# A change to a kernel

A Trainium2 kernel in raw Bass. Each change is traced through the code before it is run; then its result is given, and at the end why.

## The inputs

From the reference program:

~~~python
D_MODEL = 1024
BATCH = 1
SEQ = 512
DEPTH = 2
DEC_BATCH = 8
DEC_SEQ = 8
PAST_LEN = 4096
PAGE_SIZE = 128
N_META = 16
H_RET = 4
DK_RET = 128
DV_RET = 128
H_HGRN = 4
DK_HGRN = 128
DV_HGRN = 128
D_RET = H_RET * DV_RET
D_HGRN = H_HGRN * DV_HGRN
D_IN_AB = 2 * H_RET * DK_RET + 2 * D_RET + 2 * H_HGRN * DK_HGRN + 2 * D_HGRN
D_MIX_AB = D_RET + D_HGRN
RET_CHUNK = 128
HGRN_CHUNK = 16
ROPE_BASE = 10000.0
D_RNN = 1024
N_LRU_BLOCKS = 8
LRU_BLOCK = D_RNN // N_LRU_BLOCKS
CONV_W_LRU = 4
LRU_C = 8.0
D_FF = 2816
CONV_W_FFN = 3
LN_EPS = 1e-5
DEEPNORM_ALPHA = (2.0 * DEPTH) ** 0.25
DEEPNORM_BETA = (8.0 * DEPTH) ** -0.25
kernel_name = 'hybrid_retention_hgrn2_rglru_convffn_step'
~~~

The reference program's inputs, by name, type and shape:

~~~text
x_prompt: float32 [1, 512, 1024]
x_sample: float32 [8, 8, 1024]
state_ret: float32 [8, 4, 128, 128]
state_hgrn: float32 [8, 4, 128, 128]
state_rglru_h: float32 [8, 1024]
state_rglru_conv: float32 [8, 3, 1024]
state_ffn_conv: float32 [2, 8, 2, 2816]
meta_tokens: float32 [16, 1024]
w_in_ab: float32 [1024, 4096]
w_out_ab: float32 [1024, 1024]
hgrn_lb_logits: float32 [3, 512]
hgrn_norm_w: float32 [128]
w_in_c: float32 [1024, 2048]
conv_w_c: float32 [4, 1024]
conv_b_c: float32 [1024]
w_gate_a: float32 [8, 128, 128]
b_gate_a: float32 [1024]
w_gate_x: float32 [8, 128, 128]
b_gate_x: float32 [1024]
lru_lambda: float32 [1024]
w_out_c: float32 [1024, 1024]
ln_mix_g: float32 [2, 1024]
ln_mix_b: float32 [2, 1024]
ln_ffn_g: float32 [2, 1024]
ln_ffn_b: float32 [2, 1024]
w_ffn_up: float32 [2, 1024, 5632]
ffn_conv_w: float32 [2, 3, 2816]
ffn_conv_b: float32 [2, 2816]
w_ffn_down: float32 [2, 2816, 1024]
~~~

## The kernel

This version passes the check below. Parts that the changes do not touch are left out, as marked.

~~~python
from contextlib import ExitStack
import numpy as np
import concourse.bass as bass
from concourse import mybir
F32 = mybir.dt.float32
F32R = mybir.dt.float32r
BF16 = mybir.dt.bfloat16
I8 = mybir.dt.int8
ALU = mybir.AluOpType
ACT = mybir.ActivationFunctionType
P = 128
D = 1024
KT = D // P
META, SEQ, NB, NS = 16, 512, 8, 8
NP = META + SEQ
T = NP + NB * NS
HT = T // 2
BLK = NP // P
TAIL = T - BLK * P
TP = NP - BLK * P
HEADS = 4
PAST = 4096
DFF = 2816
FT = DFF // P
GROUPS = [8, 8, 6]
ALPHA = float((2.0 * 2) ** 0.25)
EPS = 1e-5
LRU_C = 8.0
LEVELS = [1, 2, 4, 8, 16, 32, 64]
CW = 4
FW = 3
LU = CW - 1 + NP + NB * (NS + CW - 1)
FU = FW - 1 + NP + NB * (NS + FW - 1)
SCRW = 620
U_HEAD = 8
U_OUTAB = U_HEAD + 3 * 2 * HEADS
U_FFN0 = U_OUTAB + KT
N_FFN = 2 * FT + KT * len(GROUPS)
U_RNN = U_FFN0 + N_FFN
U_GBR = U_RNN + KT
U_OUTC = U_GBR + KT
U_FFN1 = U_OUTC + KT
U_ALL = U_FFN1 + N_FFN
O_HEAD = 4
O_OUTAB = O_HEAD + 3 * 2 * HEADS
O_FFN0 = O_OUTAB + KT
O_RNN = O_FFN0 + N_FFN
O_GBR = O_RNN + KT
O_OUTC = O_GBR + KT
O_FFN1 = O_OUTC + KT
def ffn_order():
    order, first = [], 0
    for g, n in enumerate(GROUPS):
        for j in range(first, first + n):
            order += [("u", j, g, first), ("v", j, g, first)]
        for m in range(KT):
            order.append(("d", m, g, first))
        first += n
    return order
FFN = ffn_order()
H_STAGES = [("start", -1, 1), ("sums", -1, 1), ("decays", -1, 1), ("keys", 0, 6), ("level1", 1, 0), ("level2", 1, 2), ("level3", 1, 5),
            ("level4", 1, 7), ("level5", 2, 1), ("level6", 2, 4), ("level7", 2, 6), ("last", 2, 7),
            ("output", 3, 1), ("moment", 3, 4), ("norm", 3, 4), ("mixed", 3, 4)]
R_STAGES = [("start", 0, 3), ("keys", 1, 0), ("last", 1, 1), ("output", 1, 3), ("moment", 2, 1),
            ("norm", 2, 1), ("mixed", 2, 1)]
TURNS = ["start", "moment", "sums", "norm", "decays", "mixed"]
def schedule():
# ... lines 68 to 80 left out
    return at
def unit_tiles(u):
    for base in (U_FFN0, U_FFN1):
        if base <= u < base + N_FFN and FFN[u - base][0] == "d":
            return GROUPS[FFN[u - base][2]]
    return KT
def layout(names):
    at, out = 0, {}
    for name, w in names:
        out[name] = (at, w)
        at += w
    return out, at
CONST, NCONST = layout([
# ... lines 94 to 97 left out
PARAM, NPARAM = layout([
# ... lines 99 to 103 left out
SMALL, NSMALL = layout([
# ... lines 105 to 107 left out
def constants():
    c = np.zeros((P, NCONST), np.float32)
    def put(name, a):
        at, w = CONST[name]
        c[:a.shape[0], at:at + w] = a
# ... lines 113 to 117 left out
    pos = np.concatenate([np.arange(NP), np.tile(PAST + np.arange(NS), NB)]).astype(np.float32)
# ... lines 119 to 129 left out
    for g in gamma:
# ... lines 131 to 135 left out
        wq.append(np.tile(np.concatenate([g ** (i + 1.0), g ** (off + 1.0)]), (P, 1)))
# ... lines 137 to 140 left out
        dec.append(np.tile([g ** float(P), g ** float(TP), g ** float(NS)], (P, 1)))
# ... lines 142 to 148 left out
def restarts():
    t = np.arange(T)
    rows = [np.where(t >= NP, (t - NP) % NS != 0, t % n != 0) for n in (TP, P)]
    return np.tile(np.concatenate(rows), (P, 1)).astype(np.float32)
def level_masks():
    i = np.arange(P)
    j = i[:, None]
    out = [(i[None, :] == j)]
    for s in LEVELS:
        out.append((i[None, :] // (2 * s) == j // (2 * s)) & (i[None, :] // s % 2 == 1) & (j // s % 2 == 0))
    return np.concatenate(out, 1).astype(np.float32)
def trunk(nc, xT, weights, gates, params, consts, tables, s_ret, s_hgrn, yT, ret_out, hgrn_out, small_out):
    with ExitStack() as ctx:
        def sb(name, shape, dt=F32):
            return ctx.enter_context(nc.sbuf_tensor(name, shape, dt))
        def sem(name):
            return ctx.enter_context(nc.semaphore(name))
        RAWS, SLOTS = 2, 3
        raw = sb("raw", [P, RAWS, KT * P])
        whi = sb("whi", [P, SLOTS, KT * P], F32R)
        wlo = sb("wlo", [P, SLOTS, KT * P], F32R)
# ... lines 170 to 174 left out
        Y = sb("Y", [P, KT, T])
        S = sb("S", [P, 10, SCRW])
        V = sb("V", [P, 2, BLK + 1, HEADS * P])
        KV = sb("KV", [P, BLK + 1 + NB, P])
# ... lines 179 to 181 left out
        C = sb("C", [P, NCONST])
        W = sb("W", [P, NPARAM])
        M = sb("M", [P, (1 + len(LEVELS)) * P], I8)
# ... lines 185 to 188 left out
        NM = (1 + len(LEVELS)) * P
        wide = S[:].rearrange("p a b -> p (a b)")[:, 0:NM + 2 * T]
        GW = V[:].rearrange("p a b c -> p (a b c)")[:, 0:2 * D]
        PS = ctx.enter_context(nc.psum_tensor("PS", [P, 8, 512], F32))
        acc = [PS[:, 0:2, :], PS[:, 2:4, :]]
        SC = PS[:, 4:6, :].rearrange("p a b -> p (a b)")
        OT = PS[:, 6:8, :].rearrange("p a b -> p (a b)")
        side = [SC, OT]
        def const(name, a=0, b=None, rows=P):
            at, w = CONST[name]
            return C[0:rows, at + a:at + (w if b is None else b)]
        def par(name, i, n=1):
            at, _ = PARAM[name]
            return W[:, at + i:at + i + n]
        def out_small(name, i, n):
            at, _ = SMALL[name]
            return small[:, at + i:at + i + n]
        def halves(row):
            return row.rearrange("p (a b) -> p a b", a=2)
        def batches(row, b=NB):
            return row.rearrange("p (b s) -> p b s", b=b)
        w_raw = [sem(f"weights_loaded{i}") for i in range(RAWS)]
        w_hi, w_lo = sem("weights_hi"), sem("weights_lo")
        full = [sem("acc0_full"), sem("acc1_full")]
        free = [sem("acc0_free"), sem("acc1_free")]
# ... lines 214 to 242 left out
        def steps(eng, chain):
            count = {}
            def done(ins, signal=None, value=None):
                s = chain if signal is None else signal
                count[id(s)] = count.get(id(s), 0) + 1
                ins.then_inc(s, 1)
                eng.wait_ge(s, value or count[id(s)])
            return done
        def slot_used(eng, u):
            if u < U_HEAD:
                eng.wait_ge(v_tail, u + 1)
            else:
                o = output_of(u)
                eng.wait_ge(full[o % 2], o // 2 + 1)
        def is_h(n):
            return n % 2 == 0
        R_SG, R_HQ, R_HG = 0, 1, 2
        R_K, R_KS, R_Q, R_QS, R_RG = 3, 4, 5, 6, 7
        (T0, T1, B16, B128, E1, KW, QW, Z0, Z1, AT) = range(10)
        ZR = (Z1, Z0, KW)
        def s(i, a=0, b=T):
            return S[:, i, a:b]
        @block.sync
        def _(sp):
            x_tiles = xT.rearrange("(k p) t -> p k t", p=P)
            for i in range(KT // 2):
                sp.dma_start(Y[:, 2 * i:2 * i + 2, :], x_tiles[:, 2 * i:2 * i + 2, :]).then_inc(x_loaded[i], 16)
                if i < RAWS:
                    sp.dma_start(raw[:, i, :], weights[i, :, :]).then_inc(w_raw[i], 16)
            for u in range(RAWS, U_ALL):
                if u == U_HEAD - 2:
                    sp.dma_start(W[:], params).then_inc(loaded, 16)
                    sp.dma_start(wide, tables).then_inc(loaded, 16)
                    sp.dma_start(C[:], consts).then_inc(loaded, 16)
                n = unit_tiles(u) * P
                sp.wait_ge(w_lo, u - RAWS + 1)
                sp.dma_start(raw[:, u % RAWS, 0:n], weights[u, :, 0:n]).then_inc(w_raw[u % RAWS], 16)
                if u == U_FFN0:
                    sp.wait_ge(mix_lo, 2 * HEADS)
                    sp.dma_start(GW, gates).then_inc(gw_loaded, 16)
# ... lines 283 to 285 left out
            sp.dma_start(small_out, small).then_inc(y_out, 16)
            sp.wait_ge(y_out, 16 * KT + 16)
        @block.gpsimd
        def _(pool):
            def load_states(n):
                src = (s_hgrn if is_h(n) else s_ret)[:, n // 2, :, :].rearrange("b d v -> d b v")
                pool.dma_start(S0[:, n % 2, :, :], src).then_inc(st_in[n % 2], 16)
            def store_states(n):
                pool.wait_ge(mix_lo, n + 1)
                dst = hgrn_out if is_h(n) else ret_out
                pool.dma_start(dst[1:1 + NB, n // 2, :, :].rearrange("b d v -> d b v"),
                               S0[:, n % 2, :, :]).then_inc(st_out, 16)
                pool.dma_start(dst[0, n // 2, :, :], Sc[:, BLK + 1, :]).then_inc(st_out, 16)
            load_states(0)
            load_states(1)
            for u in range(U_ALL):
                n = unit_tiles(u) * P
                pool.wait_ge(w_hi, u + 1)
                pool.tensor_tensor(wlo[:, u % SLOTS, 0:n], raw[:, u % RAWS, 0:n],
                                   whi[:, u % SLOTS, 0:n].bitcast(F32), ALU.subtract).then_inc(w_lo, 1)
                head, part = divmod(u - U_HEAD, 3)
                if 2 <= head < 2 * HEADS + 2 and part == 1:
                    store_states(head - 2)
                if 2 <= head < 2 * HEADS and part == 2:
                    pool.wait_ge(st_out, 32 * (head - 1))
                    load_states(head)
            pool.wait_ge(st_out, 32 * 2 * HEADS)
        @block.tensor
        def _(pe):
            def products(dst, wh, wl, h, lo, first, last):
                pe.matmul(dst, wh, h, start=first, stop=False)
                pe.matmul(dst, wh, lo, start=False, stop=False)
                return pe.matmul(dst, wl, h, start=False, stop=last)
            def gemm(u, o, hi, lo, k_ready=None, k0=0, both=False, side=None):
                n = unit_tiles(u)
                for k in range(n):
                    if k_ready:
                        pe.wait_ge(k_ready, k0 + k + 1)
                    cols = slice(k * P, k * P + P)
                    for i in range(2 if both else 1):
                        a = acc[(o + i) % 2]
                        slot = (u + i) % SLOTS
                        if k == 0:
                            pe.wait_ge(w_lo, u + i + 1)
                            if o + i >= 2:
                                pe.wait_ge(free[(o + i) % 2], (o + i) // 2)
                        for half in range(2):
                            t = slice(half * HT, half * HT + HT)
                            mm = products(a[:, half, 0:HT], whi[:, slot, cols], wlo[:, slot, cols],
                                          hi[:, k, t], lo[:, k, t], k == 0, k == n - 1)
                        if k == n - 1:
# ... lines 337 to 339 left out
            def values(which):
                for part in range(4):
                    u = 4 * which + part
                    pe.wait_ge(w_lo, u + 1)
                    if which == 0:
                        pe.wait_ge(x_lo, 2 * part + 2)
# ... lines 346 to 349 left out
                    for k in range(2 * part, 2 * part + 2):
                        cols = slice((k % 2) * 4 * P, (k % 2 + 1) * 4 * P)
                        for b in range(BLK + 1):
                            n = P if b < BLK else TAIL
                            dst = PS[0:n, b, :]
                            tok = slice(b * P, b * P + n)
                            pe.matmul(dst, xhi[:, k, tok], whi[:, u % SLOTS, cols], start=(k == 0), stop=False)
                            pe.matmul(dst, xlo[:, k, tok], whi[:, u % SLOTS, cols], start=False, stop=False)
                            mm = pe.matmul(dst, xhi[:, k, tok], wlo[:, u % SLOTS, cols], start=False,
                                           stop=(k == KT - 1))
                    mm.then_inc(v_tail, 1)
# ... lines 361 to 364 left out
            def turn_keys(n):
                pe.wait_ge(kw_ok, n + 1)
                if n:
                    pe.wait_ge(mixn, n)
                for b in range(BLK + 1):
                    w = P if b < BLK else TAIL
                    mm = pe.transpose(SC[0:w, b * P:b * P + P], s(KW, b * P, b * P + w), const("ident"))
                mm.then_inc(kt_ps, 1)
            def scores(z_left, z_right, buf, width):
                for b in range(BLK + 1):
                    w = min(P, width - b * P)
                    if w > 0:
                        mm = pe.matmul(side[buf][0:w, b * P:b * P + w], s(z_left, b * P, b * P + w),
                                       s(z_right, b * P, b * P + w), start=True, stop=True)
                mm.then_inc(sc_ps, 1)
            def level(n, i):
                buf = 1 - i % 2
                if i == 0:
                    pe.wait_ge(z_ok, 8 * (n // 2) + 1)
                    q = Y[:, R_HQ, :]
                    for b in range(BLK + 1):
                        w = P if b < BLK else TAIL
                        mm = pe.matmul(side[buf][0:w, b * P:b * P + w], s(T1, b * P, b * P + w),
                                       q[:, b * P:b * P + w], start=True, stop=True)
                    mm.then_inc(sc_ps, 1)
                    return
# ... lines 391 to 397 left out
            def steps_of_states(n):
                which = 0 if is_h(n) else 1
                h = n // 2
                v = V[:, which, :, h * P:h * P + P]
                pe.wait_ge(at_ok, score_count(n + 1))
                pe.wait_ge(kt_ok, n + 1)
                for b in range(BLK + 1):
                    w = P if b < BLK else TP
                    mm = pe.matmul(SC[:, b * P:b * P + P], kT[0:w, b, :], v[0:w, b, :], start=True, stop=True)
                mm.then_inc(ds_ps, 1)
            def outputs(n):
# ... lines 409 to 411 left out
                for b in range(BLK):
                    cols = slice(b * P, b * P + P)
                    mm = pe.matmul(OT[:, cols], v[:, b, :], s(AT, b * P, b * P + P), start=True, stop=(b == 0))
                    if b == 1:
                        pe.wait_ge(sc_ok, n + 1)
                    if b:
                        mm = pe.matmul(OT[:, cols], Sc[:, b, :], s(QW, b * P, b * P + P), start=False, stop=True)
                a = BLK * P
                pe.matmul(OT[:, a:NP], Sc[:, BLK, :], s(QW, a, NP), start=True, stop=False)
                pe.wait_ge(st_in[n % 2], 16 * (n // 2 + 1))
                for b in range(NB):
                    c = NP + NS * b
                    pe.matmul(OT[:, c:c + NS], S0[:, n % 2, b, :], s(QW, c, c + NS), start=False, stop=False)
                pe.matmul(OT[:, a:T], v[0:TAIL, BLK, :], S[0:TAIL, AT, a:T], start=False, stop=True).then_inc(o_ps, 1)
            def sample_steps(n):
                pe.wait_ge(o_sb, n + 1)
                if is_h(n):
                    pe.wait_ge(o_sq, n + 1)
                pe.wait_ge(vx_ok, n + 1)
                for c in range(2):
                    mm = pe.matmul(OT[:, 512 * c:512 * c + 512], kT[0:TAIL, BLK, :],
                                   VX[0:TAIL, 4 * c:4 * c + 4, :].rearrange("p b v -> p (b v)"), start=True, stop=True)
                mm.then_inc(dx_ps, 1)
            def mean_of(row):
                for half in range(2):
                    mm = pe.matmul(PS[:, 4 + half, 0:HT], const("mean_h"), s(row, half * HT, half * HT + HT),
                                   start=True, stop=True)
                mm.then_inc(st_ps, 1)
            def head_side(u, k):
                for name, n in at_stage.get((u, k), []):
                    if name == "keys":
                        turn_keys(n)
                        if is_h(n):
                            level(n, 0)
                        else:
                            for b in range(BLK + 1):
                                w = P if b < BLK else TAIL
                                mm = pe.matmul(OT[0:w, b * P:b * P + w], s(KW, b * P, b * P + w),
                                               s(T0, b * P, b * P + w), start=True, stop=True)
                            mm.then_inc(sc_ps, 1)
                    elif name.startswith("level"):
                        level(n, int(name[5:]))
                    elif name == "output":
                        steps_of_states(n)
                        outputs(n)
                        sample_steps(n)
                        if not is_h(n):
                            mean_of(Z0)
                    elif name == "moment":
                        pe.wait_ge(o_sq, n + 1)
                        mean_of(Z1)
            def layer_norm_moments(ln):
                pe.wait_ge(sums, ln + 1)
                for i in range(2):
                    for half in range(2):
                        mm = pe.matmul(PS[:, 4 + 2 * i + half, 0:HT], const("mean_d"),
                                       s(Z0 + i, half * HT, half * HT + HT), start=True, stop=True)
                mm.then_inc(ln_ps, 1)
            def ffn(layer):
                ub, ob = (U_FFN0, O_FFN0) if layer == 0 else (U_FFN1, O_FFN1)
                for i, (kind, j, g, first) in enumerate(FFN):
                    if kind == "d":
                        gemm(ub + i, ob + i, hhi, hlo, h_lo, (FT + KT) * layer + first)
                    elif i == 0:
                        gemm(ub, ob, xhi, xlo, x_lo, KT * (1 + 2 * layer), both=True)
                    elif i > 1:
                        gemm(ub + i, ob + i, xhi, xlo)
                layer_norm_moments(2 * layer + 1)
# ... lines 480 to 513 left out
        def _(act):
            done = steps(act, act_s)
            def wait_full(o):
                act.wait_ge(full[o % 2], o // 2 + 1)
            def weights_hi(u):
                if u >= U_ALL:
                    return
                n = unit_tiles(u) * P
                act.wait_ge(w_raw[u % RAWS], 16 * (u // RAWS + 1))
                if u >= SLOTS:
                    slot_used(act, u - SLOTS)
                act.activation(whi[:, u % SLOTS, 0:n], raw[:, u % RAWS, 0:n], ACT.Copy).then_inc(w_hi, 1)
            def evac_values(which):
                for b in range(2):
                    wait_full(2 * which + b)
                    done(act.activation(V[:, which, 2 * b:2 * b + 2, :], acc[b], ACT.Copy), free[b], which + 1)
                done(act.activation(V[0:TAIL, which, BLK, :], PS[0:TAIL, BLK, :], ACT.Copy), v_ready)
# ... lines 531 to 547 left out
            def log_of_f(n):
                if is_h(n):
                    act.wait_ge(f_ok, n // 2 + 1)
                    done(act.activation(s(T0), s(T0), ACT.Ln), logf)
            def decays(n):
                act.wait_ge(b_ok, n // 2 + 1)
                done(act.activation(s(E1), s(B128), ACT.Exp))
                done(act.activation(s(KW), s(KW), ACT.Exp), eb)
            def level(n, i):
                sz = LEVELS[i - 1]
                w = level_width(sz)
                act.wait_ge(diff, 7 * (n // 2) + i)
                z = s(ZR[i % 3], 0, w).rearrange("p (n a b) -> p n a b", a=2, b=sz)
                done(act.activation(z[:, :, 0, :], z[:, :, 0, :], ACT.Exp, scale=-1.0))
                done(act.activation(z[:, :, 1, :], z[:, :, 1, :], ACT.Exp), dec)
            def keys(n):
                act.wait_ge(kt_ps, n + 1)
                src = SC[:, 0:BLK * P].rearrange("p (b d) -> p b d", b=BLK)
                tail = SC[0:TAIL, BLK * P:BLK * P + P]
                if is_h(n):
                    done(act.activation(kT[:, 0:BLK, :], src, ACT.Copy))
                    done(act.activation(kT[0:TAIL, BLK, :], tail, ACT.Copy), kt_ok)
                else:
                    h = n // 2
                    done(act.activation(kT[:, 0:BLK, :], src, ACT.Identity, scale=const("wk", 2 * h, 2 * h + 1)))
                    done(act.activation(kT[0:TAIL, BLK, :], tail, ACT.Identity,
                                        scale=const("wk", 2 * h + 1, 2 * h + 2, TAIL)), kt_ok)
            def output(n):
                act.wait_ge(o_ps, n + 1)
                done(act.activation(s(Z0), OT[:, 0:T], ACT.Copy), o_sb)
                if is_h(n):
                    done(act.activation(s(Z1), OT[:, 0:T], ACT.Square), o_sq)
                else:
                    act.wait_ge(cen, n // 2 + 1)
                    done(act.activation(s(Z1), s(Z0), ACT.Square), o_sq)
            def root(n):
                act.wait_ge(st_ps, moment_count(n + 1))
                done(act.activation(halves(s(Z1)), PS[:, 4:6, 0:HT], ACT.Ln, bias=const("eps")))
                done(act.activation(s(Z1), s(Z1), ACT.Exp, scale=-0.5), rstd)
            def mixed(n):
                act.wait_ge(mixn, n + 1)
                done(act.activation(hhi[:, n, :], s(Z0), ACT.Copy), mix_hi)
            def head_side(u, k):
                for name, n in at_stage.get((u, k), []):
                    if name == "start":
                        log_of_f(n)
                    elif name == "keys":
                        keys(n)
                        if is_h(n):
                            level(n, 1)
                    elif name.startswith("level"):
                        if int(name[5:]) < len(LEVELS):
                            level(n, int(name[5:]) + 1)
                    elif name == "output":
                        output(n)
                    elif name == "moment":
                        root(n)
                    elif name == "sums":
                        decays(n)
                    elif name == "mixed":
                        mixed(n)
            def squares(o, m):
                act.wait_ge(free[o % 2], o // 2 + 1)
                done(act.activation(s(T0 + m % 2), Y[:, m, :], ACT.Square), sq_ok)
            def layer_norm(ln):
                done(act.activation(lam[:, 0:1], const("eps"), ACT.Ln))
                act.wait_ge(var, ln + 1)
                done(act.activation(s(T1), s(T1), ACT.Ln, bias=const("eps")))
                done(act.activation(s(T1), s(T1), ACT.Exp, scale=-0.5), ln_r)
                which, layer = ("ffn" if ln % 2 else "mix"), ln // 2
                for m in range(KT):
                    act.wait_ge(ln_c, KT * ln + m + 1)
                    done(act.activation(Y[:, m, :], Y[:, m, :], ACT.Identity,
                                        scale=par(f"ln_{which}_g", layer * KT + m),
                                        bias=par(f"ln_{which}_b", layer * KT + m)), ln_x)
                    if ln < 3:
                        done(act.activation(xhi[:, m, :], Y[:, m, :], ACT.Copy), x_hi)
            def ffn(layer):
                ub, ob = (U_FFN0, O_FFN0) if layer == 0 else (U_FFN1, O_FFN1)
                act.wait_ge(pads, 2 * layer + 1)
                for i, (kind, j, g, first) in enumerate(FFN):
                    weights_hi(ub + i + 2)
                    o = ob + i
                    jj = layer * FT + j
                    if kind == "u":
                        wait_full(o)
                        if j >= 2:
                            act.wait_ge(conv, jj - 1)
                        a = acc[o % 2]
                        r = S[:, j % 2, 0:FU]
                        tail = r[:, FW - 1 + NP:FU].rearrange("p (b s) -> p b s", b=NB)
                        smp = a[:, 1, NP - HT:HT].rearrange("p (b s) -> p b s", b=NB)
                        hist = par("fconv0", jj * NB * (FW - 1), NB * (FW - 1))
                        done(act.activation(tail[:, :, 0:FW - 1], batches(hist), ACT.Copy))
                        done(act.activation(tail[:, :, FW - 1:], smp, ACT.Copy))
                        done(act.activation(r[:, FW - 1:FW - 1 + HT], a[:, 0, 0:HT], ACT.Copy))
                        done(act.activation(r[:, FW - 1 + HT:FW - 1 + NP], a[:, 1, 0:NP - HT], ACT.Copy), u_sb)
                        done(act.activation(out_small("fc_p", jj * (FW - 1), FW - 1),
                                            a[:, 1, NP - HT - FW + 1:NP - HT], ACT.Copy))
                        done(act.activation(batches(out_small("fc_s", jj * NB * (FW - 1), NB * (FW - 1))),
                                            smp[:, :, NS - FW + 1:], ACT.Copy), free[o % 2], o // 2 + 1)
                    elif kind == "v":
                        act.wait_ge(conv, jj + 1)
                        row = S[:, 2 + j % 2, 0:FU - FW + 1]
                        done(act.activation(row, row, ACT.Gelu_apprx_tanh), gel)
                        act.wait_ge(free[o % 2], o // 2 + 1)
                        done(act.activation(hhi[:, j - first, :], s(4 + j % 2), ACT.Copy), h_hi)
                    elif g == len(GROUPS) - 1:
                        squares(o, j)
                layer_norm(2 * layer + 1)
            for k in range(KT):
                act.wait_ge(x_loaded[k // 2], 16)
# ... lines 660 to 673 left out
            for n in range(2 * HEADS):
                for part in range(3):
# ... lines 676 to 679 left out
                    evac_head(n, part)
            weights_hi(U_OUTAB + 2)
            for k in range(KT):
                head_side(U_OUTAB, k)
            for m in range(KT):
                if m:
                    weights_hi(U_OUTAB + m + 2)
                squares(O_OUTAB + m, m)
            layer_norm(0)
            ffn(0)
            act.wait_ge(pads, 2)
            for m in range(KT):
                weights_hi(U_RNN + m + 2)
                o = O_RNN + m
                wait_full(o)
# ... lines 695 to 708 left out
            def gates_of(m):
                for g in range(2):
                    act.wait_ge(gate_ps, 2 * m + g + 1)
                    done(act.activation(halves(s(gate_row(m, g))), PS[:, 4 + 2 * g:6 + 2 * g, 0:HT], ACT.Tanh,
                                        scale=0.5, bias=lam[:, (5 + g) * KT + m:(5 + g) * KT + m + 1]), gate_sb)
            def mix_high(m):
                act.wait_ge(hmul, m + 1)
                done(act.activation(hhi[:, m, :], s(8), ACT.Copy), h_hi)
# ... lines 717 to 719 left out
            for m in range(KT):
                weights_hi(U_GBR + m + 2)
                r = s(gate_row(m, 0))
                act.wait_ge(la, m + 1)
# ... lines 724 to 733 left out
                done(act.activation(halves(s(7)), acc[o % 2][:, :, 0:HT], ACT.Gelu_apprx_tanh), free[o % 2], o // 2 + 1)
            mix_high(KT - 1)
            for m in range(KT):
                weights_hi(U_OUTC + m + 2)
                squares(O_OUTC + m, m)
            layer_norm(2)
            ffn(1)
        @block.vector
        def _(dve):
            done = steps(dve, dve_s)
            tt, ts, stt = dve.tensor_tensor, dve.tensor_scalar, dve.scalar_tensor_tensor
            def wait_full(o):
                dve.wait_ge(full[o % 2], o // 2 + 1)
            def free_of(o):
                dve.wait_ge(free[o % 2], o // 2 + 1)
            def pre_h(n):
                h = n // 2
                free_of(O_HEAD + 3 * n + 1)
                done(ts(s(T0), Y[:, R_SG, :], lbc[:, 16 + h:17 + h], lbc[:, 20 + h:21 + h], ALU.mult, ALU.add))
                done(ts(s(T1), s(T0), -1.0, 1.0, ALU.mult, ALU.add), f_ok)
            def running_sums(n):
                h = n // 2
                dve.wait_ge(logf, h + 1)
                done(dve.tensor_tensor_scan(s(B16), keep[:, 0, :], s(T0), 0.0, ALU.mult, ALU.add))
                done(dve.tensor_tensor_scan(s(B128), keep[:, 1, :], s(T0), 0.0, ALU.mult, ALU.add))
                for a, b, w in ((0, BLK * P, P), (BLK * P, NP, TP), (NP, T, NS)):
                    v = s(B128, a, b).rearrange("p (n w) -> p n w", w=w)
                    last = v[:, :, w - 1:w].broadcast_to([P, (b - a) // w, w])
                    ins = tt(s(KW, a, b).rearrange("p (n w) -> p n w", w=w), last, v, ALU.subtract)
                    done(ins, b_ok if b == T else None)
            def decayed(n):
                h = n // 2
                dve.wait_ge(eb, h + 1)
                done(tt(s(QW), Y[:, R_HQ, :], s(E1), ALU.mult))
                done(tt(s(KW), s(T1), s(KW), ALU.mult), kw_ok)
                done(dve.memset(s(AT), 0.0), z_ok)
# ... lines 770 to 783 left out
            def level_differences(n, i):
                sz = LEVELS[i - 1]
                w = level_width(sz)
                bsum = s(B16 if sz <= 8 else B128, 0, w).rearrange("p (n w) -> p n w", w=2 * sz)
                z = s(ZR[i % 3], 0, w)
                if i >= 4:
                    dve.wait_ge(sc_ps, score_count(n) + i - 2)
                if i == 2:
                    dve.wait_ge(kt_ps, n + 1)
                done(tt(z.rearrange("p (n w) -> p n w", w=2 * sz), bsum,
                        bsum[:, :, sz - 1:sz].broadcast_to([P, w // (2 * sz), 2 * sz]), ALU.subtract), diff)
            def level_operands(n, i):
                sz = LEVELS[i - 1]
                w = level_width(sz)
                z = s(ZR[i % 3], 0, w)
                dve.wait_ge(dec, 7 * (n // 2) + i)
                zz = z.rearrange("p (n a b) -> p n a b", a=2, b=sz)
                k = s(T1, 0, w).rearrange("p (n a b) -> p n a b", a=2, b=sz)
                q = Y[:, R_HQ, 0:w].rearrange("p (n a b) -> p n a b", a=2, b=sz)
                done(tt(zz[:, :, 0, :], zz[:, :, 0, :], k[:, :, 0, :], ALU.mult))
                done(tt(zz[:, :, 1, :], zz[:, :, 1, :], q[:, :, 1, :], ALU.mult), z_ok)
            def keep_scores(n, i):
# ... lines 806 to 814 left out
                if w > BLK * P:
                    r = w - BLK * P
                    done(dve.copy_predicated(S[0:r, AT, BLK * P:w], M[0:r, i * P:i * P + r], buf[0:r, BLK * P:w]), at_ok)
            def decay(n, col, kind):
                h = n // 2
                return s(E1, col, col + 1) if is_h(n) else const("rdec", 3 * h + kind, 3 * h + kind + 1)
            def output(n):
                h = n // 2
# ... lines 823 to 836 left out
                if not is_h(n):
                    dve.wait_ge(st_ps, moment_count(n) + 1)
                    done(tt(halves(s(Z0)), halves(s(Z0)), PS[:, 4:6, 0:HT], ALU.subtract), cen)
            def norm(n):
                dve.wait_ge(rstd, n + 1)
                if is_h(n):
                    done(stt(s(Z0), s(Z0), par("norm_w", 0), s(Z1), ALU.mult, ALU.mult))
                else:
                    done(tt(s(Z0), s(Z0), s(Z1), ALU.mult))
                free_of(O_HEAD + 3 * n + 2)
                done(tt(s(Z0), s(Z0), Y[:, R_HG if is_h(n) else R_RG, :], ALU.mult), mixn)
            def mixed(n):
                dve.wait_ge(mix_hi, n + 1)
                done(tt(hlo[:, n, :], s(Z0), hhi[:, n, :].bitcast(F32), ALU.subtract), mix_lo)
            def sample_states(n):
                dve.wait_ge(dx_ps, n + 1)
                for b in range(NB):
                    done(stt(S0[:, n % 2, b, :], S0[:, n % 2, b, :], decay(n, NP + NS * b + NS - 1, 2),
                             OT[:, b * P:b * P + P], ALU.mult, ALU.add))
            def keep_retention(n):
                h = n // 2
                dve.wait_ge(sc_ps, score_count(n + 1))
                c = const("dmask", h * (P + TAIL), (h + 1) * (P + TAIL))
                done(tt(s(AT, 0, BLK * P).rearrange("p (n w) -> p n w", w=P),
                        OT[:, 0:BLK * P].rearrange("p (n w) -> p n w", w=P),
                        c[:, 0:P].rearrange("p (n w) -> p n w", n=1).broadcast_to([P, BLK, P]), ALU.mult))
                done(tt(S[0:TAIL, AT, BLK * P:T], OT[0:TAIL, BLK * P:T], c[0:TAIL, P:P + TAIL], ALU.mult), at_ok)
            def head_side(u, k):
                for name, n in at_stage.get((u, k), []):
                    if name == "start":
                        if n:
                            dve.wait_ge(o_ps, n)
                        (pre_h if is_h(n) else pre_r)(n)
                    elif name == "keys":
                        if is_h(n):
                            level_differences(n, 1)
                            keep_scores(n, 0)
                            level_operands(n, 1)
                    elif name.startswith("level"):
                        i = int(name[5:])
                        if i < len(LEVELS):
                            level_differences(n, i + 1)
                            keep_scores(n, i)
                            level_operands(n, i + 1)
                    elif name == "last":
                        if is_h(n):
                            keep_scores(n, len(LEVELS))
                        else:
                            keep_retention(n)
                    elif name == "output":
                        output(n)
                    elif name == "moment":
                        sample_states(n)
                    elif name == "sums":
                        running_sums(n)
                    elif name == "norm":
                        norm(n)
                    elif name == "decays":
                        decayed(n)
                    elif name == "mixed":
                        mixed(n)
            def add_square(m):
                dve.wait_ge(sq_ok, sq_base[0] + m + 1)
                if m == 0:
                    done(dve.tensor_copy(s(Z1), s(T0)))
                else:
                    done(tt(s(Z1), s(Z1), s(T0 + m % 2), ALU.add), sums if m == KT - 1 else None)
            sq_base = [0]
            def add_tile(o, m, from_x, stats):
                a = acc[o % 2][:, :, 0:HT]
                y = halves(Y[:, m, :])
                if from_x:
                    done(tt(Y[:, m, :], xhi[:, m, :].bitcast(F32), xlo[:, m, :].bitcast(F32), ALU.add))
                wait_full(o)
                if from_x:
                    done(stt(y, y, ALPHA, a, ALU.mult, ALU.add), free[o % 2], o // 2 + 1)
                else:
                    done(tt(y, a, y, ALU.add), free[o % 2], o // 2 + 1)
                if stats:
                    if m == 0:
                        done(dve.tensor_copy(s(Z0), Y[:, 0, :]))
                    else:
                        done(tt(s(Z0), s(Z0), Y[:, m, :], ALU.add))
                        add_square(m - 1)
            def layer_norm(ln):
                add_square(KT - 1)
                sq_base[0] += KT
                dve.wait_ge(ln_ps, ln + 1)
                mu, v = halves(s(T0)), halves(s(T1))
                done(dve.tensor_copy(mu, PS[:, 4:6, 0:HT]))
                done(tt(v, mu, mu, ALU.mult))
                done(tt(v, PS[:, 6:8, 0:HT], v, ALU.subtract), var)
                for m in range(KT):
                    done(tt(Y[:, m, :], Y[:, m, :], s(T0), ALU.subtract))
                    if m == 0:
                        dve.wait_ge(ln_r, ln + 1)
                    done(tt(Y[:, m, :], Y[:, m, :], s(T1), ALU.mult), ln_c)
                    if m and ln < 3:
                        x_low(ln, m - 1)
                if ln < 3:
                    x_low(ln, KT - 1)
            def x_low(ln, m):
                dve.wait_ge(x_hi, KT * (ln + 1) + m + 1)
                done(tt(xlo[:, m, :], Y[:, m, :], xhi[:, m, :].bitcast(F32), ALU.subtract), x_lo)
            def ffn(layer):
                ob = O_FFN0 if layer == 0 else O_FFN1
                hb = layer * (FT + KT)
                for r in range(2):
                    done(dve.memset(S[:, r, 0:FW - 1], 0.0), pads if r else None)
                for i, (kind, j, g, first) in enumerate(FFN):
                    o = ob + i
                    jj = layer * FT + j
                    if kind == "u":
                        u_n = layer * (FT + KT) + j
                        dve.wait_ge(u_sb, u_n + 1)
                        r, y = S[:, j % 2, :], S[:, 2 + j % 2, 0:FU - FW + 1]
                        n = FU - FW + 1
                        done(ts(y, r[:, 0:n], par("ffn_conv_w", (layer * FW) * FT + j),
                                par("ffn_conv_b", layer * FT + j), ALU.mult, ALU.add))
                        for q in range(1, FW):
                            done(stt(y, r[:, q:q + n], par("ffn_conv_w", (layer * FW + q) * FT + j), y,
                                     ALU.mult, ALU.add), conv if q == FW - 1 else None)
                    elif kind == "v":
                        dve.wait_ge(gel, jj + 1)
                        wait_full(o)
                        a = acc[o % 2]
                        y, ht = S[:, 2 + j % 2, :], S[:, 4 + j % 2, :]
                        done(tt(ht[:, 0:HT], a[:, 0, 0:HT], y[:, 0:HT], ALU.mult))
                        done(tt(ht[:, HT:NP], a[:, 1, 0:NP - HT], y[:, HT:NP], ALU.mult))
                        yt = y[:, NP + FW - 1:FU].rearrange("p (b s) -> p b s", b=NB)[:, :, 0:NS]
                        done(tt(batches(ht[:, NP:T]), a[:, 1, NP - HT:HT].rearrange("p (b s) -> p b s", b=NB), yt,
                                ALU.mult), free[o % 2], o // 2 + 1)
                        dve.wait_ge(h_hi, hb + j + 1)
                        done(tt(hlo[:, j - first, :], s(4 + j % 2), hhi[:, j - first, :].bitcast(F32), ALU.subtract), h_lo)
                    else:
                        add_tile(o, j, g == 0, g == len(GROUPS) - 1)
                layer_norm(2 * layer + 1)
            for k in range(KT):
                x_low(-1, k)
            dve.wait_ge(loaded, 48)
            done(dve.tensor_copy(M[:], wide[:, 0:NM]))
            done(dve.tensor_copy(keep[:].rearrange("p a t -> p (a t)"), wide[:, NM:]))
            lg = par("lb", 0, 3 * HEADS)
            H4 = HEADS
            mx = lbc[:, 12:16]
            done(tt(mx, lg[:, 0:H4], lg[:, H4:2 * H4], ALU.max))
            done(tt(mx, mx, lg[:, 2 * H4:3 * H4], ALU.max))
            for r in range(3):
                done(tt(lbc[:, r * H4:r * H4 + H4], lg[:, r * H4:r * H4 + H4], mx, ALU.subtract), lb_d if r == 2 else None)
            dve.wait_ge(lb_a, 1)
            done(tt(mx, lbc[:, 0:4], lbc[:, 4:8], ALU.add))
# ... lines 988 to 997 left out
            done(dve.memset(q, 1.0 / 17))
            for i in range(15, 0, -2):
                done(tt(q, q, z2, ALU.mult))
                done(ts(q, q, 1.0 / i, None, ALU.add))
            done(tt(q, q, z, ALU.mult))
            done(ts(e, q, 2.0, None, ALU.mult))
            done(ts(lam[:, KT:2 * KT], par("lru_lambda", 0, KT), 0.0, None, ALU.min))
            done(tt(lam[:, KT:2 * KT], lam[:, KT:2 * KT], lam[:, 0:KT], ALU.subtract))
            done(ts(lam[:, KT:2 * KT], lam[:, KT:2 * KT], 0.5 * LRU_C, None, ALU.mult))
            done(ts(lam[:, 5 * KT:7 * KT], par("b_gate_a", 0, 2 * KT), 0.5, None, ALU.mult), half_b)
            dve.wait_ge(v_ready, 2)
            for u in range(U_HEAD, U_OUTAB + 1):
                for k in range(KT):
                    head_side(u, k)
            for m in range(KT):
                add_tile(O_OUTAB + m, m, True, True)
            layer_norm(0)
            ffn(0)
            for r in range(2):
                done(dve.memset(S[:, r, 0:CW - 1], 0.0), pads if r else None)
            for m in range(KT):
                dve.wait_ge(u_sb, FT + m + 1)
                r, t = S[:, m % 2, :], S[:, 2 + m % 2, :]
                n = LU - CW + 1
                done(ts(t[:, 0:n], r[:, 0:n], par("conv_w_c", m), par("conv_b_c", m), ALU.mult, ALU.add))
                for q in range(1, CW - 1):
                    done(stt(t[:, 0:n], r[:, q:q + n], par("conv_w_c", q * KT + m), t[:, 0:n], ALU.mult, ALU.add))
                q = CW - 1
                w = par("conv_w_c", q * KT + m)
                done(stt(Y[:, m, 0:NP], r[:, q:q + NP], w, t[:, 0:NP], ALU.mult, ALU.add))
                def tail(row):
                    return row[:, q + NP:LU].rearrange("p (b s) -> p b s", b=NB)
                done(stt(batches(Y[:, m, NP:T]), tail(r)[:, :, q:], w, tail(t)[:, :, 0:NS], ALU.mult, ALU.add), xc_ok)
            first = slice(NP, T, NS)
            def log_a(m):
                dve.wait_ge(gate_sb, 2 * m + 2)
                r, i = s(gate_row(m, 0)), s(gate_row(m, 1))
                done(ts(r, r, 1.0, lam[:, KT + m:KT + m + 1], ALU.add, ALU.mult), la)
                done(stt(i, i, 1.0, Y[:, m, :], ALU.add, ALU.mult))
            def mix_low(m):
                dve.wait_ge(h_hi, FT + m + 1)
                done(tt(hlo[:, m, :], s(8), hhi[:, m, :].bitcast(F32), ALU.subtract), h_lo)
            log_a(0)
            for m in range(KT):
                r, i, a = s(gate_row(m, 0)), gate_row(m, 1), a_row(m)
                dve.wait_ge(aa, m + 1)
                done(tt(s(5), s(a), s(a), ALU.mult))
                done(stt(r, s(5), 1.0, r, ALU.add, ALU.mult), w2)
                if m + 1 < KT:
                    log_a(m + 1)
                if m:
                    mix_low(m - 1)
                dve.wait_ge(mult, m + 1)
                done(tt(s(i), s(i), r, ALU.mult))
                t8 = lbc[:, 0:NB]
                done(tt(t8, S[:, a, first], par("h0", m * NB, NB), ALU.mult))
                done(tt(S[:, i, first], S[:, i, first], t8, ALU.add))
                done(dve.memset(S[:, a, first], 0.0))
                done(dve.tensor_tensor_scan(s(6), s(a), s(i), 0.0, ALU.mult, ALU.add))
                free_of(O_GBR + m)
                done(tt(s(8), s(6), s(7), ALU.mult), hmul)
                done(dve.tensor_copy(out_small("h_p", m, 1), S[:, 6, NP - 1:NP]))
                done(dve.tensor_copy(out_small("h_s", m * NB, NB), S[:, 6, NP + NS - 1:T:NS]))
            mix_low(KT - 1)
            for m in range(KT):
                add_tile(O_OUTC + m, m, True, True)
            layer_norm(2)
            ffn(1)
def gate_row(m, g):
    return (2, 3, 0, 1)[2 * (m % 2) + g]
def a_row(m):
    return (4, 9)[m % 2]
def level_width(sz):
    return T if 2 * sz <= NS else (NP if 2 * sz <= TP else BLK * P)
def score_count(n):
    return (1 + len(LEVELS)) * ((n + 1) // 2) + n // 2
def moment_count(n):
    return (n + 1) // 2 + 2 * (n // 2)
def output_of(u):
    if u < U_RNN:
        return u - U_HEAD + O_HEAD
    if u < U_GBR:
        return u - U_RNN + O_RNN
    return u - U_GBR + O_GBR
def tile_units(w):
    k, m = w.shape
    return np.ascontiguousarray(w.reshape(k // P, P, m // P, P).transpose(2, 1, 0, 3)).reshape(m // P, P, k)
def columns(v):
    v = np.asarray(v)
    return np.moveaxis(v.reshape(v.shape[:-1] + (v.shape[-1] // P, P)), -1, 0).reshape(P, -1)
def weight_stream(i):
# ... lines 1089 to 1099 left out
    out.append(tile_units(np.stack([wo[1], wo[0]], 1).reshape(D, D)))
    def ffn(layer):
        up, down = tile_units(i["w_ffn_up"][layer]), i["w_ffn_down"][layer]
        first = 0
        for n in GROUPS:
            for j in range(first, first + n):
                out.append(up[j:j + 1])
                out.append(up[FT + j:FT + j + 1])
            d = np.zeros((KT, P, KT * P), np.float32)
            d[:, :, 0:n * P] = tile_units(down[first * P:(first + n) * P])
            out.append(d)
            first += n
# ... lines 1112 to 1118 left out
def kernel(**inputs):
# ... lines 1120 to 1124 left out
    def put(name, a):
        at, w = PARAM[name]
        params[:, at:at + w] = a
# ... lines 1128 to 1142 left out
    args = [nc.dram_tensor(k, a.shape, mybir.dt.from_np(a.dtype), kind="ExternalInput").ap() for k, a in arrays.items()]
    shapes = {"yT": (D, T), "ret_out": (1 + NB, HEADS, P, P), "hgrn_out": (1 + NB, HEADS, P, P), "small_out": (P, NSMALL)}
    args += [nc.dram_tensor(k, sh, F32, kind="ExternalOutput").ap() for k, sh in shapes.items()]
# ... lines 1146 to 1149 left out
    def get(name):
        at, w = SMALL[name]
        return small[:, at:at + w]
# ... lines 1153 to 1164 left out
~~~

## The check

Each version is built for the chip and then run in the instruction-level simulator with its race detector on. The run must end, and the outputs must be finite and agree with the reference within bounds. A version can fail by a data race, a semaphore race, a deadlock, NaN or inf, wrong values, a read of memory that it has not written, or a refusal by the build. The simulator fills memory that was never written with NaN and refuses most reads of bytes that still belong to an earlier tile.

## Change 1, to the kernel above

~~~diff
--- before.py
+++ after.py
@@ -298,7 +298,7 @@
                 pool.dma_start(dst[0, n // 2, :, :], Sc[:, BLK + 1, :]).then_inc(st_out, 16)
             load_states(0)
             load_states(1)
-            for u in range(U_ALL):
+            for u in range(U_OUTAB + 2):
                 n = unit_tiles(u) * P
                 pool.wait_ge(w_hi, u + 1)
                 pool.tensor_tensor(wlo[:, u % SLOTS, 0:n], raw[:, u % RAWS, 0:n],
@@ -746,6 +746,14 @@
                 dve.wait_ge(full[o % 2], o // 2 + 1)
             def free_of(o):
                 dve.wait_ge(free[o % 2], o // 2 + 1)
+            def weights_lo(u):
+                if u >= U_ALL:
+                    return
+                n = unit_tiles(u) * P
+                dve.wait_ge(w_hi, u + 1)
+                dve.wait_ge(w_lo, u)
+                tt(wlo[:, u % SLOTS, 0:n], raw[:, u % RAWS, 0:n], whi[:, u % SLOTS, 0:n].bitcast(F32),
+                   ALU.subtract).then_inc(w_lo, 1)
             def pre_h(n):
                 h = n // 2
                 free_of(O_HEAD + 3 * n + 1)
@@ -902,7 +910,8 @@
                 else:
                     done(tt(s(Z1), s(Z1), s(T0 + m % 2), ALU.add), sums if m == KT - 1 else None)
             sq_base = [0]
-            def add_tile(o, m, from_x, stats):
+            def add_tile(u, o, m, from_x, stats):
+                weights_lo(u + 2)
                 a = acc[o % 2][:, :, 0:HT]
                 y = halves(Y[:, m, :])
                 if from_x:
@@ -939,6 +948,7 @@
                 dve.wait_ge(x_hi, KT * (ln + 1) + m + 1)
                 done(tt(xlo[:, m, :], Y[:, m, :], xhi[:, m, :].bitcast(F32), ALU.subtract), x_lo)
             def ffn(layer):
+                ub = U_FFN0 if layer == 0 else U_FFN1
                 ob = O_FFN0 if layer == 0 else O_FFN1
                 hb = layer * (FT + KT)
                 for r in range(2):
@@ -946,6 +956,8 @@
                 for i, (kind, j, g, first) in enumerate(FFN):
                     o = ob + i
                     jj = layer * FT + j
+                    if kind != "d":
+                        weights_lo(ub + i + 2)
                     if kind == "u":
                         u_n = layer * (FT + KT) + j
                         dve.wait_ge(u_sb, u_n + 1)
@@ -969,7 +981,7 @@
                         dve.wait_ge(h_hi, hb + j + 1)
                         done(tt(hlo[:, j - first, :], s(4 + j % 2), hhi[:, j - first, :].bitcast(F32), ALU.subtract), h_lo)
                     else:
-                        add_tile(o, j, g == 0, g == len(GROUPS) - 1)
+                        add_tile(ub + i, o, j, g == 0, g == len(GROUPS) - 1)
                 layer_norm(2 * layer + 1)
             for k in range(KT):
                 x_low(-1, k)
@@ -1010,12 +1022,13 @@
                 for k in range(KT):
                     head_side(u, k)
             for m in range(KT):
-                add_tile(O_OUTAB + m, m, True, True)
+                add_tile(U_OUTAB + m, O_OUTAB + m, m, True, True)
             layer_norm(0)
             ffn(0)
             for r in range(2):
                 done(dve.memset(S[:, r, 0:CW - 1], 0.0), pads if r else None)
             for m in range(KT):
+                weights_lo(U_RNN + m + 2)
                 dve.wait_ge(u_sb, FT + m + 1)
                 r, t = S[:, m % 2, :], S[:, 2 + m % 2, :]
                 n = LU - CW + 1
@@ -1039,6 +1052,7 @@
                 done(tt(hlo[:, m, :], s(8), hhi[:, m, :].bitcast(F32), ALU.subtract), h_lo)
             log_a(0)
             for m in range(KT):
+                weights_lo(U_GBR + m + 2)
                 r, i, a = s(gate_row(m, 0)), gate_row(m, 1), a_row(m)
                 dve.wait_ge(aa, m + 1)
                 done(tt(s(5), s(a), s(a), ALU.mult))
@@ -1060,7 +1074,7 @@
                 done(dve.tensor_copy(out_small("h_s", m * NB, NB), S[:, 6, NP + NS - 1:T:NS]))
             mix_low(KT - 1)
             for m in range(KT):
-                add_tile(O_OUTC + m, m, True, True)
+                add_tile(U_OUTC + m, O_OUTC + m, m, True, True)
             layer_norm(2)
             ffn(1)
 def gate_row(m, g):
~~~

### Trace

1. Hunks in order.
- Pool loop: `range(U_ALL)` becomes `range(U_OUTAB + 2)`. It touches `wlo`, `raw`, `whi`, `w_hi` and `w_lo`, and in the same body the `store_states`/`load_states` calls with `st_in`, `st_out` and `mix_lo`.
- New `weights_lo(u)` on the vector engine: waits `w_hi` and `w_lo`, subtracts into `wlo`, increments `w_lo`.
- `add_tile` gains `u` and calls `weights_lo(u + 2)` first.
- `ffn` gains `ub`; for "u" and "v" it calls `weights_lo(ub + i + 2)`, and for "d" it passes `ub + i` to `add_tile`.
- The OUTAB and OUTC `add_tile` calls gain the unit number.
- The RNN and GBR loops call `weights_lo(U_RNN + m + 2)` and `weights_lo(U_GBR + m + 2)`.

2. Constants. U_HEAD = 8 and U_OUTAB = 8 + 24 = 32. U_FFN0 = 40. N_FFN = 44 + 24 = 68, so U_RNN = 108, U_GBR = 116, U_OUTC = 124, U_FFN1 = 132 and U_ALL = 200. The pool loop now runs u = 0..33.

3. Does every unit get its low part exactly once? Pool makes 0..33. On the vector engine OUTAB m = 0..7 gives 34..41, FFN0 i = 0..67 gives 42..109, RNN 110..117, GBR 118..125, OUTC 126..133, and FFN1 134..201, of which 200 and 201 return at `if u >= U_ALL`. The cover of 34..199 has no gap and no repeat.

4. Can two engines incrementing `w_lo` confuse a wait? At u = 34, `dve.wait_ge(w_lo, u)` asks for 34, which is all of Pool's increments. At u = 35 it asks for 35, reached only after the vector engine's own first subtraction completes. So value u + 1 always means unit u, and the handover is ordered by that line.

5. Are `raw`, `whi` and `wlo` protected on the new engine? For u = 34 the wait `w_hi >= 35` means the ScalarE copy of unit 34 has completed, itself after `w_raw`, so `raw` and `whi` are written. Slot 34 % 3 = 1 last held unit 31; ScalarE ran `slot_used(act, 31)` before writing `whi`, so the matmuls on that slot had finished, `wlo` included. Sync reloads `raw` for unit 36 only after `w_lo >= 35`, the completion of the subtraction. The operands are two SBUF inputs and an SBUF output, all from partition 0, legal on VectorE; the Trainium skill's SBUF page lists two-input VectorE work as contending with GpSimd reads, which costs time only.

6. Does a cycle arise at the OUTAB start? Vector finishes `head_side(32, k)` before `add_tile(32, ...)`. PE's gemms for 32 and 33 need `w_lo` 33 and 34, both from Pool. `weights_lo(34)` needs ScalarE's `weights_hi(34)`, issued before its own `head_side(U_OUTAB, k)`, which needs `full` for unit 31 and no later vector work. At m = 1 `weights_lo(35)` needs `weights_hi(35)`, which follows `squares(O_OUTAB, 0)`; that waits for the `free` given by vector's m = 0 tile, already issued. At m = 7 the same holds with `squares` of m = 6. No cycle there.

7. FFN trips. At i = 0 vector asks for unit 42; ScalarE issues `weights_hi(42)` first in its i = 0, after the norm whose vector half precedes. At i = 1, unit 43 needs `full` of unit 40, while PE has w_lo for 40 and 41 from OUTAB m = 6 and 7. At i = 2, unit 44 follows ScalarE's i = 1 body, which needs `conv` and `free` from vector's i = 1, both earlier in its stream. The "d" trips follow the OUTAB pattern. Nothing circular appears. `gemm` is partly left out, but the waits printed are on `w_lo`, `free` and `k_ready`.

8. RNN and GBR. ScalarE issues `weights_hi` first in each trip, and vector asks in the same trip. In GBR, `log_a(0)` precedes `weights_lo(118)` and wants `gate_sb`; the lines between ScalarE's loops are left out, so only the printed order can be checked. ScalarE's `la` wait at m = 1 is met by `log_a(1)` in vector's m = 0, before vector's next `weights_lo`. No cycle is visible.

9. The untracked subtraction: it does not pass through `done`, so `dve_s` counts do not shift. Its neighbours touch `Y`, `S`, `W`, `lbc` and PSUM, none of which overlap `wlo`. Vector's next subtraction in another slot waits on `w_lo` anyway.

10. What else lived in the shortened Pool loop? It also carries
`head, part = divmod(u - U_HEAD, 3)` and
`if 2 <= head < 2 * HEADS + 2 and part == 1: store_states(head - 2)`.
The stores happen at head = 2..9, part 1, that is u = 8 + 3·head + 1: head 2 at u = 15 stores n = 0; head 5 at u = 24 stores n = 3; head 8 at u = 33 stores n = 6; head 9 at u = 36 stores n = 7. The last trip is now u = 33, where divmod(25, 3) = (8, 1). So n = 6 is stored and n = 7 is not.

11. Loads: head 2..7 with part 2, the last at u = 8 + 21 + 2 = 31. All of them remain. Their waits `32 * (head - 1)` reach 192 at head 7, met by stores 0..5, so Pool does get through to its last trip.

12. Who meets the final Pool wait? `pool.wait_ge(st_out, 32 * 2 * HEADS)` asks for 256. Each `store_states` issues two DMAs of 16, so 32. Seven calls give 7 · 32 = 224. All eight calls would have given exactly 256, in agreement with the earlier code. No other printed line increments `st_out`, and no later Pool instruction exists to issue store 7. The value stays at 224 and Pool waits for ever.

13. Would another fault show earlier? The missing store also leaves `ret_out[:, 3]` unwritten for every sequence, but outputs are compared only after a run that ends. The other engines do not depend on Pool after u = 33, so they run to their ends and Pool alone stays blocked.

14. Weighing: the vector subtractions look ordered by `w_hi` and `w_lo`, and no race was found. The stranded `st_out` wait is certain on every schedule, with 224 against 256. The forecast is a hang at the end of the Pool stream; the lost state of retention head 3 would come second as wrong or unwritten output.

Verdict before the run: it deadlocks (chance of passing: 2 in 100).

### Result

The version deadlocked.

~~~text
DeadlockException: Deadlock detected!
simulate(): machine quiescent with 5 timeline(s) still parked — deadlock:
  Core 0: PL is stuck at I-17036 (UnconditionalBranch, just after kernel.py:298): states_stored (Sem120) is 224 and must be >= 256. Everything found on this core that adds to it has run; PL I-581 (DMACopy, kernel.py:298) is the last in program order.
  Core 0: DVE is stuck at I-17045 (EventSemaphore, just after kernel.py:942): barrier_Pool_Activation_PE_DVE_SP_release (Sem97) is 0 and must be >= 1. PL I-17050 (EventSemaphore) would add 4, but comes 3 instructions after I-17036, where PL is stuck.
  Core 0: ACT is stuck at I-17041 (EventSemaphore, just after kernel.py:620): barrier_Pool_Activation_PE_DVE_SP_release (Sem97) is 0 and must be >= 1. PL I-17050 (EventSemaphore) would add 4, but comes 3 instructions after I-17036, where PL is stuck.
  Core 0: PE is stuck at I-17043 (EventSemaphore, just after kernel.py:467): barrier_Pool_Activation_PE_DVE_SP_release (Sem97) is 0 and must be >= 1. PL I-17050 (EventSemaphore) would add 4, but comes 3 instructions after I-17036, where PL is stuck.
  Core 0: SP is stuck at I-17047 (EventSemaphore, just after kernel.py:286): barrier_Pool_Activation_PE_DVE_SP_release (Sem97) is 0 and must be >= 1. PL I-17050 (EventSemaphore) would add 4, but comes 3 instructions after I-17036, where PL is stuck.
~~~

## Trying a fix

Steps 10 to 12 of the trace found this: Sem120, states_stored, is `st_out`, with its 224 against the 256 asked for. PL I-581 at kernel.py:298 is the last store of head 6. Head 7 needs its store after the shortened loop.

~~~diff
--- before.py
+++ after.py
@@ -310,4 +310,5 @@
                     pool.wait_ge(st_out, 32 * (head - 1))
                     load_states(head)
+            store_states(2 * HEADS - 1)
             pool.wait_ge(st_out, 32 * 2 * HEADS)
         @block.tensor
~~~

The added call issues the eighth pair of DMAs, so `st_out` reaches 256 and `ret_out[:, 3]` is written. It still waits for `mix_lo` 8, which the vector engine gives before `add_tile` and after the last writes of `S0`. Nothing later depends on Pool. The remaining risk is a fault in the moved subtractions around the left-out lines of the RNN and GBR loops, but the other engines reached the closing barrier in the failed run. Chance of passing: 94 in 100.

The patched version passed the check.

The run confirms that the count now reaches the final wait and that the moved subtractions pass the race detector; the patched version was not run on a chip. The patch cures the fault: it issues the missing state store itself, leaves the wait as strict as before, and gives up no part of the change. The try's "Nothing later depends on Pool" leaves out the closing barrier, at which the other four engines wait for Pool. That `mix_lo` 8 comes after the last write of `S0` rests partly on the left-out `schedule`; the race detector found nothing against it.

## Why change 1 failed

The rule comes from the code and the message: a wait whose remaining increments are never issued cannot pass. Before the change, the loop over `range(U_ALL)` passed u = 36, so every store that the wait after it counts had been issued.

By the code a chip would hang as well (not run), with the last retention head's states unstored.

The trace in hindsight. Step 12 decided it, on the trip count of step 10.

Step 13 is false where it says "Pool alone stays blocked": five timelines are parked, the other four at the end barrier.

Step 7 is false in "`conv` and `free` from vector's i = 1": the `conv` value awaited there is incremented by the "u" trip, i = 0; `free` does come from i = 1. The conclusion there stands. Step 9's list of what the neighbours touch is incomplete: `add_tile` also reads `xhi` and `xlo`, and `x_low` and `mix_low` write `xlo` and `hlo`. The patched version, with the same subtractions, passed the race detector, so the conclusion of step 9 stands.

Steps 7 and 8 leaned partly on left-out lines. The first run settles that the subtractions moved to the vector engine do not block: every other engine reached the end barrier.

To carry over. When a loop is shortened because one of its jobs moves to another engine, list every other job in its body and recount the increments that the waits after the loop expect.
